# A change to a kernel

A Trainium2 kernel in raw Bass. Each change is traced through the code before it is run; then its result is given, and at the end why.

## The inputs

From the reference program:

~~~python
D_MODEL = 1024
BATCH = 1
SEQ = 256
DEPTH = 2
HEAD_DIM = 64
ROPE_THETA = 10000.0
LN_EPS = 1e-5
A_HEADS = 8
IDX_HEADS = 8
IDX_DIM = 32
DSA_TOPK = 256
DSA_QBLOCK = 128
B_HEADS = 8
B_GROUPS = ((128, 1), (512, 4), (2048, 16))
B_QBLOCK = 128
C_HEADS = 8
MOBA_BLOCK = 256
MOBA_TOPK = 3
MOBA_QCHUNK = 32
N_EXPERTS = 64
N_GROUPS = 8
TOPK_GROUPS = 4
TOP_K = 8
EXPERT_DIM = 256
SHARED_DIM = 256
ROUTED_SCALE = 2.5
ALPHA = (2 * DEPTH) ** 0.25
BETA = (8 * DEPTH) ** -0.25
IN_WIDTHS = (A_HEADS * HEAD_DIM, HEAD_DIM, HEAD_DIM, IDX_HEADS * IDX_DIM, IDX_DIM, IDX_HEADS,
             B_HEADS * HEAD_DIM, B_HEADS * HEAD_DIM, B_HEADS * HEAD_DIM,
             C_HEADS * HEAD_DIM, C_HEADS * HEAD_DIM, C_HEADS * HEAD_DIM,
             D_MODEL, D_MODEL, D_MODEL)
IN_WIDTH = sum(IN_WIDTHS)
kernel_name = 'hybrid_dsa_dilated_moba_moe_block'
F32 = jnp.float32
_drawn_inputs = setup_inputs
def setup_inputs(seed: int = 0) -> dict:
    key = jax.random.key(seed)
    ks = jax.random.split(key, 24)
    D, L = D_MODEL, DEPTH
    nrm = lambda k, shape, s: jax.random.normal(k, shape, F32) * s
    return {
        'x': nrm(ks[0], (BATCH, SEQ, D), 1.0),
        'c': nrm(ks[1], (BATCH, D), 1.0),
        'ada_w': nrm(ks[2], (L, D, 6 * D), 0.1 * D ** -0.5),
        'ada_b': nrm(ks[3], (L, 6 * D), 0.01),
        'w_in': nrm(ks[4], (L, D, IN_WIDTH), D ** -0.5),
        'ik_norm_g': 1.0 + nrm(ks[5], (L, IDX_DIM), 0.02),
        'ik_norm_b': nrm(ks[6], (L, IDX_DIM), 0.02),
        'w_br_a': nrm(ks[7], (L, A_HEADS * HEAD_DIM, D), (A_HEADS * HEAD_DIM) ** -0.5),
        'w_br_b': nrm(ks[8], (L, B_HEADS * HEAD_DIM, D), (B_HEADS * HEAD_DIM) ** -0.5),
        'w_br_c': nrm(ks[9], (L, C_HEADS * HEAD_DIM, D), (C_HEADS * HEAD_DIM) ** -0.5),
        'w_out': nrm(ks[10], (L, D, D), BETA * D ** -0.5),
        'ln1_g': 1.0 + nrm(ks[11], (L, D), 0.02),
        'ln1_b': nrm(ks[12], (L, D), 0.02),
        'w_router': nrm(ks[13], (L, D, N_EXPERTS), D ** -0.5),
        'router_bias': nrm(ks[14], (L, N_EXPERTS), 0.01),
        'w_gate': nrm(ks[15], (L, N_EXPERTS, D, EXPERT_DIM), D ** -0.5),
        'w_up': nrm(ks[16], (L, N_EXPERTS, D, EXPERT_DIM), D ** -0.5),
        'w_down': nrm(ks[17], (L, N_EXPERTS, EXPERT_DIM, D), BETA * EXPERT_DIM ** -0.5),
        'ws_gate': nrm(ks[18], (L, D, SHARED_DIM), D ** -0.5),
        'ws_up': nrm(ks[19], (L, D, SHARED_DIM), D ** -0.5),
        'ws_down': nrm(ks[20], (L, SHARED_DIM, D), BETA * SHARED_DIM ** -0.5),
        'ln2_g': 1.0 + nrm(ks[21], (L, D), 0.02),
        'ln2_b': nrm(ks[22], (L, D), 0.02),
    }
def setup_inputs(seed=0):
    import zlib
    import numpy as np
    out = dict(_drawn_inputs(seed))
    spreads = {}
    factors = {}
    for name, (base, spread) in spreads.items():
        noise = np.random.default_rng([zlib.crc32(name.encode()), seed]).standard_normal(out[name].shape)
        drawn = base * np.exp(spread * noise) if base else spread * noise
        out[name] = __import__('jax').numpy.asarray(drawn.astype(out[name].dtype))
    for name, factor in factors.items():
        out[name] = (out[name] * factor).astype(out[name].dtype)
    return out
~~~

## The kernel

This version passes the check below. Parts that the changes do not touch are left out, as marked.

~~~python
from contextlib import ExitStack
# ... lines 2 to 7 stand in the diff
P = 128
NEG = -1.0e30
SELECTED = -5.0e29
LIMIT = 64
def build(nc, x, cT, ada_w, adaT_b, ada_b, w_in, ik_gb, w_br_a, w_br_b, w_br_c, w_out, ln_gb,
          w_router, router_bias, w_gate, w_up, w_down, ws_gate, ws_up, ws_down,
          ident_c, perm_c, rope_c, ropei_tok_c, mask_c, before_c, slot_c, out):
    L, D, WIN = w_in.shape
    S = x.shape[0]
    E, F = w_gate.shape[1], w_gate.shape[3]
    DH, IH, ID = 64, 8, 32
    KD = D // P
    KF = F // P
    NT = S // P
    SC = 512
# ... lines 23 to 29 left out
    KALL = sum(KEYS)
    A_Q, A_SMALL, B_Q, B_K, B_V, C_Q, C_K, C_V, G_A = 0, 512, 936, 1448, 1960, 2472, 2984, 3496, 4008
# ... lines 32 to 46 stand in the diff
    NP = E // 2
    with ExitStack() as ctx:
        def sb(name, shape, dt=F32):
            return ctx.enter_context(nc.sbuf_tensor(name, shape, dt))
# ... lines 51 to 61 stand in the diff
        ropei_tok = sb("ropei_tok", [P, 2, NT, ID // 2])
        masks = sb("masks", [P, 3, KALL])
# ... lines 64 to 76 stand in the diff
        esum = sb("esum", [P, 4, NT])
        rden = sb("rden", [P, 4, NT])
# ... lines 79 to 90 stand in the diff
        def part(*shape):
# ... lines 92 to 107 left out
        oT = [part(4, S) for _ in range(3)]
# ... lines 109 to 114 left out
        lg = yacc[:].rearrange("p t d -> p (t d)")[:, 0:4 * KALL].rearrange("p (a n) -> p a n", a=4)
        pT = part(2, KALL)
# ... lines 117 to 132 stand in the diff
        ki_done = sb("ki_done", [P, 1])
# ... lines 134 to 143 left out
            (rbias[:].rearrange("p l e -> p (l e)"), router_bias.rearrange("l e -> (l e)").partition_broadcast(P)),
# ... lines 145 to 151 stand in the diff
        wd_free = sem("wd_free")
# ... lines 153 to 156 left out
        acc_ready = sem("acc_ready")
        mod_done = sem("mod_done")
        mod_read = sem("mod_read")
        xT_done = sem("xT_done")
        uT_ready = sem("uT_ready")
# ... lines 162 to 181 left out
        gb_done = sem("gb_done")
        eg_ready = sem("eg_ready")
        merged_done = sem("merged_done")
# ... lines 185 to 187 left out
        norm_done = sem("norm_done")
        router_done = sem("router_done")
# ... lines 190 to 193 left out
        sh_down = sem("sh_down")
# ... lines 195 to 197 left out
        def per_layer(name):
            return [sem(f"{name}{l}") for l in range(L)]
# ... lines 200 to 210 stand in the diff
        pool_chain = sem("pool_chain")
        out_stored = sem("out_stored")
        class Chain:
            def __init__(self, eng, s):
                self.eng, self.s, self.n, self.turn = eng, s, 0, 0
            def __call__(self, ins):
# ... lines 217 to 236 stand in the diff
                    sp.wait_ge(acc_ready, N_ADA * l + j + 1)
                elif kind in rope_at:
# ... lines 239 to 262 stand in the diff
                elif kind in WIN_AT or kind == "gate":
                    c0 = WIN_AT[kind] if kind in WIN_AT else G_A + j * SC
                    w = SMALL if kind == "small" else SC
# ... lines 266 to 274 stand in the diff
                elif kind == "ln":
# ... lines 276 to 287 stand in the diff
                for m, w in enumerate((w_gate, w_up)):
                    sp.dma_start(experts[:, slot, :, m, :],
                                 w[l, bass.ds(e0, 2)].rearrange("e (p k) c -> p e (k c)", k=KD)).then_inc(gu_landed[slot], 16)
                if used is not None:
                    sp.wait_ge(wd_free, used)
# ... lines 293 to 308 stand in the diff
            sp.wait_ge(norm_done, 2 * L)
            sp.dma_start(out.rearrange("(t p) d -> p t d", p=P), xs[:]).then_inc(out_stored, 16)
            sp.wait_ge(out_stored, 16)
        @block.gpsimd
        def _(pool):
# ... lines 314 to 327 left out
        def _(pe):
# ... lines 329 to 336 left out
            def contract(dst, lhs, rhs, n):
# ... lines 338 to 357 stand in the diff
                    pe.wait_ge(rope_done, NROPE * l + r - 1)
# ... lines 359 to 365 stand in the diff
                    for b in range(blocks):
                        if r >= 2:
                            pe.wait_ge(raw_ready, NROPE * l + r - 1)
                        if name == "small" and b == 0:
                            for h in range(2):
                                ins = contract(pb[64 * h:64 * h + 64, r % 2, 0:S], lambda k: w[:, k, 0:DH],
                                               lambda k: uT[:, k, :], KD)
                        else:
# ... lines 374 to 381 stand in the diff
                        for t in range(NT):
# ... lines 383 to 385 left out
                            if g == 0:
                                contract(pb[:, 4 + t, 0:DH], lhs, lambda k: w[:, k, DH:2 * DH], KD)
                                ins = contract(pb[:, 4 + t, DH:DH + ID + IH], lhs, lambda k: w[:, k, 384:384 + ID + IH], KD)
# ... lines 389 to 397 stand in the diff
                pe.wait_ge(kiT_ready, l + 1)
                pe.wait_ge(rope_done, NROPE * (l + 1))
# ... lines 400 to 409 left out
            ORDER = [(br, h) for br in (1, 2, 0) for h in range(8)]
# ... lines 411 to 437 left out
            def attention(l):
                for i in range(HC + 3):
# ... lines 440 to 443 left out
                    if 3 <= i:
# ... lines 445 to 465 stand in the diff
                    for t in range(NT):
# ... lines 467 to 474 stand in the diff
                ins.then_inc(router_done, 1)
# ... lines 476 to 508 left out
            def compact(l):
                for k in range(KD):
                    for t in range(NT):
# ... lines 512 to 525 stand in the diff
                    pe.wait_ge(xg0_ready[l], n)
                    pe.wait_ge(gu_landed[slot], landed)
# ... lines 528 to 534 left out
                def turn(n, read):
# ... lines 536 to 554 stand in the diff
                    pe.wait_ge(hgT_ready[l], n)
                    pe.wait_ge(wd_landed[slot], landed)
# ... lines 557 to 584 left out
            for l in range(L):
                pe.wait_ge(consts_landed, 16 * N_CONSTS)
# ... lines 587 to 596 stand in the diff
                branches(l)
                mix_out(l)
                pe.wait_ge(norm_done, 2 * l + 1)
                transpose_x(2 * l + 1)
                router(l)
                wait_item(pe, l, ("sh_gu", 0))
                w = ring_ap(l, ("sh_gu", 0))
# ... lines 604 to 609 stand in the diff
# ... lines 610 to 615 left out
        def _(act):
            def cp(dst, src):
                return nc.scalar.copy(dst, src)
# ... lines 619 to 622 left out
            def rotary(l, r):
                act.wait_ge(proj_done, NROPE * l + r + 1)
                if r >= 2:
                    act.wait_ge(rope_done, NROPE * l + r - 1)
                cp(raw[:, r % 2, :], pb[:, r % 2, 0:S]).then_inc(raw_ready, 1)
# ... lines 628 to 651 left out
            def all_tokens(l):
                with act.Fori(0, E // 4) as i:
                    for e in range(4):
# ... lines 655 to 657 left out
                        nc.scalar.activation(eh[:], pb[:, 0, :], ACT.Exp, scale=-1.0).then_inc(a_exp[l], 1)
                        if e % 2:
# ... lines 660 to 667 stand in the diff
                def step(i, q, last=False):
                    n = i * 2 + (q + 1)
                    act.wait_ge(gu_free, i * 2 + (NP * l + q + 1))
                    nc.scalar.activation(sig, pb[:, 2, 0:F], ACT.Exp, scale=-1.0).then_inc(sig_ready[l], 1)
                    if not last:
# ... lines 673 to 681 stand in the diff
# ... lines 682 to 685 left out
            for l in range(L):
# ... lines 687 to 710 left out
                for j in range(NGB):
# ... lines 712 to 718 stand in the diff
                act.wait_ge(sh_gu_done, l + 1)
                nc.scalar.activation(eh[:], pb[:, 0, :], ACT.Exp, scale=-1.0).then_inc(sh_exp, 1)
# ... lines 721 to 727 left out
        def _(dve):
# ... lines 729 to 736 left out
            def mod_evacuate(l, j):
                dve.wait_ge(mod_done, N_ADA * l + j + 1)
# ... lines 739 to 776 stand in the diff
            def rotary(l, r):
                q = 2 if r in (5, 6) else 0
                dve.wait_ge(raw_ready, NROPE * l + r + 1)
                if r:
                    dve.wait_ge(rope_done, NROPE * l + r)
                v.tensor_tensor(ropetmp[:, 0, :], raw[:, r % 2, :], rope[:, q, :], ALU.mult)
                dve.wait_ge(perm_done, NROPE * l + r + 1)
                link(v.tensor_tensor(ropetmp[:, 1, :], pb[:, 2 + r % 2, 0:S], rope[:, q + 1, :], ALU.mult))
                v.tensor_tensor(ROPE_DST[r], ropetmp[:, 0, :], ropetmp[:, 1, :], ALU.add).then_inc(rope_done, 1)
            def indexer_keys(l):
                dve.wait_ge(tok_read, NTOK * l + 2)
                for t in range(NT):
                    ins = v.bn_stats(stats[:, t, :], ki_rows[:, t, 0:ID])
                link(ins)
                for t in range(NT):
                    ins = v.bn_aggr(mv[:, t, :], stats[:, t, :])
                link(ins)
                v.tensor_scalar(small[:, 2:4], mv[:, :, 1], EPS, None, ALU.add).then_inc(var_ready, 1)
                dve.wait_ge(rstd_ready, 3 * l + 1)
                kn = ki_tmp
                for t in range(NT):
                    ins = v.tensor_scalar(kn[:, t, :], ki_rows[:, t, 0:ID], mv[:, t, 0:1], small[:, 4 + t:5 + t],
                                          ALU.subtract, ALU.mult)
                link(ins)
                for t in range(NT):
                    ins = v.tensor_tensor(kn[:, t, :], kn[:, t, :], ikgb[:, l, 0, :], ALU.mult)
                link(ins)
                for t in range(NT):
                    ins = v.tensor_tensor(kn[:, t, :], kn[:, t, :], ikgb[:, l, 1, :], ALU.add)
                link(ins)
                H = ID // 2
                x1, x2 = kn[:, :, 0:H], kn[:, :, H:ID]
                v.tensor_tensor(ki_prod[:, 0], x1, ropei_tok[:, 0], ALU.mult)
                v.tensor_tensor(ki_prod[:, 1], x2, ropei_tok[:, 1], ALU.mult)
                v.tensor_tensor(ki_prod[:, 2], x2, ropei_tok[:, 0], ALU.mult)
                link(v.tensor_tensor(ki_prod[:, 3], x1, ropei_tok[:, 1], ALU.mult))
                dst = ki_tok[:, 0:NT * P].rearrange("p (t c i) -> p t c i", t=NT, c=4)
                for c in range(4):
                    v.tensor_tensor(dst[:, :, c, 0:H], ki_prod[:, 0], ki_prod[:, 1], ALU.subtract)
                    ins = v.tensor_tensor(dst[:, :, c, H:ID], ki_prod[:, 2], ki_prod[:, 3], ALU.add)
                link(v.tensor_scalar(wi[:], ki_rows[:, :, ID:ID + IH], float(IH) ** -0.5, None, ALU.mult))
                ins = v.tensor_copy(ki_done[:], wi[:, 0, 0:1])
                ins.then_inc(ki_ready, 1)
# ... lines 820 to 859 left out
            def sigmoid_den(a, link=link):
                link(v.tensor_scalar(a, a, 1.0, None, ALU.add))
                link(v.reciprocal(a, a))
            def merge(l):
# ... lines 864 to 876 stand in the diff
                for t, half in PARTS:
# ... lines 878 to 957 left out
            def all_tokens(l):
# ... lines 959 to 977 left out
                for t, half in PARTS:
                    o = slice(half * 512, half * 512 + 512)
                    ins = v.tensor_tensor(yacc[:, t, o], yacc[:, t, o], g_bc[:, 1, o], ALU.mult)
# ... lines 981 to 989 stand in the diff
# ... lines 990 to 1005 left out
                def step(i, q, turn=0):
# ... lines 1007 to 1010 left out
                    v.tensor_tensor(h_tok, sig, pb[:, 2, F:2 * F], ALU.mult).then_inc(h_tok_ready[l], 1)
                    if turn < NP - 1:
# ... lines 1013 to 1022 stand in the diff
# ... lines 1023 to 1034 left out
                for t, half in PARTS:
                    o = slice(half * 512, half * 512 + 512)
# ... lines 1037 to 1049 stand in the diff
                        logits(l, i)
# ... lines 1051 to 1070 left out
    P, NEG = 128, np.float32(-1.0e30)
    NT = S // P
# ... lines 1073 to 1095 left out
        count = np.zeros(d.shape, np.int64)
# ... lines 1097 to 1103 left out
def kernel(**inputs):
# ... lines 1105 to 1109 left out
    L, D, KD = g["w_in"].shape[0], g["w_in"].shape[1], 8
# ... lines 1111 to 1126 left out
    for name, a in arrays.items():
        a = _np.ascontiguousarray(a)
        given[f"in_{name}"] = a
        args.append(nc.dram_tensor(f"in_{name}", a.shape, _mybir.dt.from_np(a.dtype), kind="ExternalInput").ap())
    args.append(nc.dram_tensor("out_0", g["x"].shape[1:], F32, kind="ExternalOutput").ap())
# ... lines 1132 to 1134 left out
~~~

## The check

Each version is built for the chip and then run in the instruction-level simulator with its race detector on. The run must end, and the outputs must be finite and agree with the reference within bounds. A version can fail by a data race, a semaphore race, a deadlock, NaN or inf, wrong values, a read of memory that it has not written, or a refusal by the build. The simulator fills memory that was never written with NaN and refuses most reads of bytes that still belong to an earlier tile.

## Change 1, to the kernel above

~~~diff
--- before.py
+++ after.py
@@ -2,6 +2,7 @@
 import concourse.bass as bass
 from concourse import mybir
 F32 = mybir.dt.float32
+F32R = mybir.dt.float32r
 ALU = mybir.AluOpType
 ACT = mybir.ActivationFunctionType
 AX = mybir.AxisListType
@@ -32,15 +33,32 @@
     SMALL = B_Q - A_SMALL
     assert WIN == G_A + 3 * D and D == 1024 and NT == 2 and F == 256
     N_ADA = 6 * D // SC
-    RING = 3
-    items = [("ada", j) for j in range(N_ADA)]
-    items += [("qa", 0), ("small", 0), ("qb", 0), ("kb", 0), ("vb", 0), ("qc", 0), ("kc", 0), ("vc", 0)]
-    for br in range(3):
-        items += [("gate", 2 * br), ("br", br), ("gate", 2 * br + 1)]
-    items += [("wout", 0), ("wout", 1), ("ln", 0), ("sh_gu", 0), ("sh_d", 0), ("ln", 1)]
-    NI = len(items)
-    WAVES = {it: n for n, it in enumerate(items)}
-    DMAS_OF = {"sh_gu": 2, "sh_d": 2, "ln": 2}
+    items = [(0, "ada", j) for j in range(4)]
+    for l in range(L):
+        for n, name in enumerate(("qa", "small", "qb", "kb", "vb", "qc", "kc", "vc")):
+            items += [(l, name, 0), (l, "ada", 4 + n)]
+        for n in range(6):
+            items += [(l, "gate", n), (l, "br", n)]
+            if l < L - 1 and n in (1, 2, 3, 4):
+                items.append((l + 1, "ada", n - 1))
+        items += [(l, "wout", 0), (l, "wout", 1), (l, "ln", 0), (l, "sh_gu", 0), (l, "router", 0), (l, "sh_d", 0),
+                  (l, "ln", 1), (l, "scratch", 0)]
+    UNITS, UNIT = 6, KD * F
+    ONE_UNIT = ("br", "ln", "router", "sh_d", "scratch")
+    N_DMAS = {"sh_gu": 2, "ln": 2, "scratch": 0}
+    start, landed, before_in = {}, {}, {}
+    owner, count, pos = [None] * UNITS, [0] * UNITS, 0
+    for it in items:
+        size = 1 if it[1] in ONE_UNIT else 2
+        if pos + size > UNITS:
+            pos = 0
+        start[it] = pos
+        before_in[it] = {owner[u] for u in range(pos, pos + size)} - {None}
+        for u in range(pos, pos + size):
+            owner[u] = it
+        count[pos] += 16 * N_DMAS.get(it[1], 1)
+        landed[it] = count[pos]
+        pos = (pos + size) % UNITS
     WIN_AT = {"qa": A_Q, "small": A_SMALL, "qb": B_Q, "kb": B_K, "vb": B_V, "qc": C_Q, "kc": C_K, "vc": C_V}
     NROPE, NTOK, NIDX, NGB = 23, 6, NT * IH, 3 * KD
     CAP = 64
@@ -51,11 +69,22 @@
         def sem(name):
             return ctx.enter_context(nc.semaphore(name))
         pb = ctx.enter_context(nc.psum_tensor("pb", [P, 8, 512], F32))
-        ring = sb("ring", [P, RING, KD * SC])
+        ring = sb("ring", [P, UNITS * UNIT])
         experts = sb("experts", [P, 2, 2, 3, KD * F])
         xs = sb("xs", [P, NT, D])
-        uT = sb("uT", [P, KD, S])
-        yacc = sb("yacc", [P, NT, D])
+        with ExitStack() as shared:
+            def fp32(name, shape):
+                return shared.enter_context(nc.sbuf_tensor(name, shape, F32))
+            uT = fp32("uT", [P, KD, S])
+            acc = fp32("acc", [P, 2, SC])
+            yacc = fp32("yacc", [P, NT, D])
+            hbuf = fp32("hbuf", [P, 4 * S])
+            eh = fp32("eh", [P, KF * S])
+            sg = fp32("sg", [P, 2, S])
+        u_half = sb("u_half", [P, 2, NT, KD, P], F32R)
+        y_half = sb("y_half", [P, 2, D], F32R)
+        choose = sb("choose", [P, NT, P], F32R)
+        unchoose = sb("unchoose", [P, 2, S], F32R)
         ident = sb("ident", [P, P])
         perm = sb("perm", [P, 2, P])
         rope = sb("rope", [P, 4, S])
@@ -64,13 +93,11 @@
         CAUSAL, DILATED, INDEXED = 0, 1, 2
         ones = sb("ones", [P, P])
         g_bc = sb("g_bc", [P, 2, D])
-        modT = sb("modT", [P, 4, KD])
+        modT = sb("modT", [P, L, 4, KD])
         adaT_bias = sb("adaT_bias", [P, L, 4, KD])
         ikgb = sb("ikgb", [P, L, 2, ID])
         rbias = sb("rbias", [P, L, E])
         silu_c = sb("silu_c", [P, 3, KD])
-        acc = sb("acc", [P, 2, SC])
-        sg = sb("sg", [P, 2, S])
         small = sb("small", [P, 64])
         stats = sb("stats", [P, 4, 6])
         negmax = sb("negmax", [P, 4, NT])
@@ -79,12 +106,12 @@
         gates = sb("gates", [P, NT, E])
         rt = sb("rt", [P, 5, NT, E])
         top8 = sb("top8", [P, NT, 8, 8])
-        hbuf = sb("hbuf", [P, 4 * S])
+        gate_of = sb("gate_of", [P, 1])
         before = sb("before", [P, P])
         slots = sb("slots", [P, CAP])
         place = sb("place", [P, NT, E])
         flag = sb("flag", [P, 1], mybir.dt.int32)
-        eh = sb("eh", [P, KF * S])
+        weigh = sb("weigh", [P, NT, P])
         powc = sb("powc", [P, 2])
         lend = experts[:, 1].rearrange("p e m n -> p (e m n)")
         at = [0]
@@ -117,16 +144,6 @@
         raw = eh[:].rearrange("p (a n) -> p a n", a=2)
         ropetmp = hbuf[:, 512:1024].rearrange("p (a n) -> p a n", a=2)
         hT = hbuf[:, 0:KF * S].rearrange("p (k n) -> p k n", k=KF)
-        u_tok = uT[:].rearrange("p k n -> p (k n)").rearrange("p (t k c) -> p t k c", t=NT, k=KD)
-        yflat = yacc[:].rearrange("p t d -> p (t d)")
-        xg = yflat[:, 0:D].rearrange("p (k s) -> p k s", k=KD)
-        ysb = yflat[:, D:2 * D]
-        h_tok = hbuf[:, 0:F]
-        hgT = hbuf[:, F:2 * F].rearrange("p (k s) -> p k s", k=KF)
-        choose = hbuf[:, 2 * F:3 * F].rearrange("p (t s) -> p t s", t=NT)
-        weigh = hbuf[:, 3 * F:4 * F].rearrange("p (t s) -> p t s", t=NT)
-        weighT = eh[:].rearrange("p (a n) -> p a n", a=2)
-        sig = sg[:, 0, :]
         ki_rows = sb("ki_rows", [P, NT, ID + IH])
         ki_tmp = sb("ki_tmp", [P, NT, ID])
         ki_prod = sb("ki_prod", [P, 4, NT, ID // 2])
@@ -145,7 +162,7 @@
         ]
         N_CONSTS = len(CONST_LOADS)
         consts_landed = sem("consts_landed")
-        ring_landed = [sem(f"ring_landed{i}") for i in range(RING)]
+        ring_landed = [sem(f"ring_landed{u}") for u in range(UNITS)]
         gu_landed = [sem(f"gu_landed{i}") for i in range(2)]
         wd_landed = [sem(f"wd_landed{i}") for i in range(2)]
         gu_free = sem("gu_free")
@@ -200,11 +217,12 @@
         a_gu, a_exp, a_h, a_down, a_yacc, a_chain = (per_layer(n) for n in (
             "all_gu", "all_exp", "all_h", "all_down", "all_yacc", "all_chain"))
         utok_done, utok_ready = per_layer("utok_done"), per_layer("utok_ready")
+        utok_hi = per_layer("utok_hi")
         choose_ready, weigh_ready = per_layer("choose_ready"), per_layer("weigh_ready")
         xg_done, xg0_ready, xg1_ready = per_layer("xg_done"), per_layer("xg0_ready"), per_layer("xg1_ready")
         sig_ready, h_tok_ready = per_layer("sig_ready"), per_layer("h_tok_ready")
-        turned, hgT_ready, weighT_ready = per_layer("turned"), per_layer("hgT_ready"), per_layer("weighT_ready")
-        y0_done, y0_read, y1_read = per_layer("y0_done"), per_layer("y0_read"), per_layer("y1_read")
+        turned, hgT_ready, unchoose_ready = per_layer("turned"), per_layer("hgT_ready"), per_layer("unchoose_ready")
+        y0_done, y_hi, y_ready = per_layer("y0_done"), per_layer("y_hi"), per_layer("y_ready")
         scattered, c_chain = per_layer("scattered"), per_layer("compact_chain")
         yg_ready = sem("yg_ready")
         dve_chain = sem("dve_chain")
@@ -217,20 +235,23 @@
                 ins.then_inc(self.s, 1)
                 self.n += 1
                 self.eng.wait_ge(self.s, self.turn + self.n)
-        def ring_slot(l, item):
-            return (l * NI + WAVES[item]) % RING
         def ring_ap(l, item):
-            return ring[:, ring_slot(l, item)]
-        def dmas_upto(n_global):
-            return sum(DMAS_OF.get(items[n % NI][0], 1) for n in range(n_global % RING, n_global + 1, RING))
+            o = start[(l,) + item] * UNIT
+            return ring[:, o:o + UNIT * (1 if item[0] in ONE_UNIT else 2)]
         def wait_item(eng, l, item):
-            n = l * NI + WAVES[item]
-            eng.wait_ge(ring_landed[n % RING], 16 * dmas_upto(n))
+            eng.wait_ge(ring_landed[start[(l,) + item]], landed[(l,) + item])
+        def scratch(l):
+            a = ring_ap(l, ("scratch", 0))
+            return (a[:, 0:D].rearrange("p (k s) -> p k s", k=KD),
+                    a[:, D:D + F],
+                    a[:, D + F:D + 2 * F],
+                    a[:, D + 2 * F:D + 3 * F].rearrange("p (k s) -> p k s", k=KF),
+                    weigh)
         block = ctx.enter_context(nc.Block())
         @block.sync
         def _(sp):
-            def used(n):
-                l, (kind, j) = n // NI, items[n % NI]
+            def used(item):
+                l, kind, j = item
                 rope_at = {"qa": 4, "qb": 11, "kb": 15, "qc": 19, "kc": 23}
                 tok_at = {"small": 2, "vb": 4, "vc": 6}
                 if kind == "ada":
@@ -239,24 +260,27 @@
                     sp.wait_ge(proj_done, NROPE * l + rope_at[kind])
                 elif kind in tok_at:
                     sp.wait_ge(tok_done, NTOK * l + tok_at[kind])
-                elif kind == "gate":
+                elif kind in ("gate", "br"):
                     sp.wait_ge(gb_done, NGB * l + 4 * (j + 1))
-                elif kind == "br":
-                    sp.wait_ge(gb_done, NGB * l + KD * (j + 1))
                 elif kind == "wout":
                     sp.wait_ge(y_done, 4 * l + 2 * (j + 1))
                 elif kind == "ln":
                     sp.wait_ge(norm_done, 2 * l + j + 1)
                 elif kind == "sh_gu":
                     sp.wait_ge(sh_gu_done, l + 1)
+                elif kind == "router":
+                    sp.wait_ge(router_done, l + 1)
+                elif kind == "sh_d":
+                    sp.wait_ge(sh_down, l + 1)
                 else:
-                    sp.wait_ge(sh_down, l + 1)
-            def load_item(l, m):
-                n = l * NI + m
-                kind, j = items[m]
-                if n >= RING:
-                    used(n - RING)
-                dst, s = ring[:, n % RING], ring_landed[n % RING]
+                    sp.wait_ge(norm_done, 2 * l + 2)
+            def load_item(item):
+                l, kind, j = item
+                if kind == "scratch":
+                    return
+                for it in sorted(before_in[item], key=items.index):
+                    used(it)
+                dst, s = ring_ap(l, (kind, j)), ring_landed[start[item]]
                 if kind == "ada":
                     sp.dma_start(dst.rearrange("p (k c) -> p k c", k=KD),
                                  ada_w[l, :, j * SC:(j + 1) * SC].rearrange("(p k) c -> p k c", k=KD)).then_inc(s, 16)
@@ -266,9 +290,9 @@
                     sp.dma_start(dst.rearrange("p (k c) -> p k c", k=KD)[:, :, 0:w],
                                  w_in[l, :, c0:c0 + w].rearrange("(p k) c -> p k c", k=KD)).then_inc(s, 16)
                 elif kind == "br":
-                    w = (w_br_a, w_br_b, w_br_c)[j]
+                    w, c0 = (w_br_a, w_br_b, w_br_c)[j // 2], (j % 2) * SC
                     sp.dma_start(dst.rearrange("p (b c) -> p b c", b=4),
-                                 w[l].rearrange("(b p) c -> p b c", p=P)).then_inc(s, 16)
+                                 w[l, :, c0:c0 + SC].rearrange("(b p) c -> p b c", p=P)).then_inc(s, 16)
                 elif kind == "wout":
                     sp.dma_start(dst.rearrange("p (k c) -> p k c", k=KD),
                                  w_out[l, :, j * SC:(j + 1) * SC].rearrange("(k p) c -> p k c", p=P)).then_inc(s, 16)
@@ -276,12 +300,12 @@
                     for m in range(2):
                         sp.dma_start(dst[:, m * D:(m + 1) * D], ln_gb[l, j, m].partition_broadcast(P)).then_inc(s, 16)
                 elif kind == "sh_gu":
-                    sp.dma_start(dst[:, 0:KD * F], ws_gate[l].rearrange("(p k) c -> p (k c)", k=KD)).then_inc(s, 16)
-                    sp.dma_start(dst[:, KD * F:2 * KD * F], ws_up[l].rearrange("(p k) c -> p (k c)", k=KD)).then_inc(s, 16)
+                    for m, w in enumerate((ws_gate, ws_up)):
+                        sp.dma_start(dst[:, m * UNIT:(m + 1) * UNIT], w[l].rearrange("(p k) c -> p (k c)", k=KD)).then_inc(s, 16)
+                elif kind == "sh_d":
+                    sp.dma_start(dst, ws_down[l].rearrange("(p k) c -> p (k c)", k=KF)).then_inc(s, 16)
                 else:
-                    sp.dma_start(dst[:, 0:KF * D], ws_down[l].rearrange("(p k) c -> p (k c)", k=KF)).then_inc(s, 16)
-                    sp.dma_start(dst[:, KF * D:KF * D + KD * E],
-                                 w_router[l].rearrange("(p k) c -> p (k c)", k=KD)).then_inc(s, 16)
+                    sp.dma_start(dst[:, 0:KD * E], w_router[l].rearrange("(p k) c -> p (k c)", k=KD)).then_inc(s, 16)
             def load_pair(l, slot, e0, used=None):
                 if used is not None:
                     sp.wait_ge(gu_free, used)
@@ -293,16 +317,21 @@
                 sp.dma_start(experts[:, slot, :, 2, :],
                              w_down[l, bass.ds(e0, 2)].rearrange("e (p k) c -> p e (k c)", k=KF)).then_inc(wd_landed[slot], 16)
             EARLY = 2
+            at = 0
             for l in range(L):
-                for m in range(EARLY if l else 0, NI):
-                    load_item(l, m)
-                    if items[m] == ("vc", 0):
+                end = items.index((l, "scratch", 0))
+                while at < end:
+                    load_item(items[at])
+                    if items[at] == (l, "ada", 10):
                         load_pair(l, 0, 0, NP * l if l else None)
+                    at += 1
+                at += 1
                 sp.wait_ge(y_done, 4 * (l + 1))
                 load_pair(l, 1, 2)
                 if l < L - 1:
-                    for m in range(EARLY):
-                        load_item(l + 1, m)
+                    for _ in range(EARLY):
+                        load_item(items[at])
+                        at += 1
                 with sp.Fori(1, NP // 2) as i:
                     for slot in range(2):
                         load_pair(l, slot, i * 4 + 2 * slot, i * 2 + (NP * l + slot - 1))
@@ -338,20 +367,20 @@
                 for k in range(n):
                     ins = mm(dst, lhs(k), rhs(k), start=(k == 0), stop=(k == n - 1))
                 return ins
-            def modulation(l):
-                for j in range(N_ADA):
-                    pe.wait_ge(acc_ready, N_ADA * l + j + 1)
-                    if j >= 2:
-                        pe.wait_ge(mod_read, N_ADA * l + j - 1)
-                    if j // 2 in (2, 5):
-                        ins = mm(pb[:, 5 + j % 2, :], ones[:], acc[:, j % 2, :], start=True, stop=True)
-                    else:
-                        q = (0, 1, None, 2, 3)[j // 2]
-                        h = 64 * (j % 2)
-                        for k in range(KD):
-                            ins = mm(pb[h:h + 64, 7, q * KD + k:q * KD + k + 1], acc[:, j % 2, k::KD], ones[:, 0:1],
-                                     start=True, stop=True)
-                    ins.then_inc(mod_done, 1)
+            def modulation(l, j):
+                a = N_ADA * l + j
+                pe.wait_ge(acc_ready, a + 1)
+                if a >= 2:
+                    pe.wait_ge(mod_read, a if j in (5, 11) else a - 1)
+                if j // 2 in (2, 5):
+                    ins = mm(pb[:, 6, :], ones[:], acc[:, j % 2, :], start=True, stop=True)
+                else:
+                    q = (0, 1, None, 2, 3)[j // 2]
+                    h = 64 * (j % 2)
+                    for k in range(KD):
+                        ins = mm(pb[h:h + 64, 7, q * KD + k:q * KD + k + 1], acc[:, j % 2, k::KD], ones[:, 0:1],
+                                 start=True, stop=True)
+                ins.then_inc(mod_done, 1)
             def rotate_half(r, l):
                 pe.wait_ge(raw_ready, NROPE * l + r + 1)
                 if r >= 2:
@@ -359,7 +388,7 @@
                 mm(pb[:, 2 + r % 2, 0:S], perm[:, 1 if r in (5, 6) else 0, :], raw[:, r % 2, :], start=True, stop=True)\
                     .then_inc(perm_done, 1)
             def projections(l):
-                r = 0
+                r = turned_upto = 0
                 for name, blocks in (("qa", 4), ("small", 3), ("qb", 4), ("kb", 4), ("vb", 0), ("qc", 4), ("kc", 4), ("vc", 0)):
                     wait_item(pe, l, (name, 0))
                     w = ring_ap(l, (name, 0)).rearrange("p (k c) -> p k c", k=KD)
@@ -374,8 +403,9 @@
                             c0 = b * P if name != "small" else 2 * DH + (b - 1) * P
                             ins = contract(pb[:, r % 2, 0:S], lambda k: w[:, k, c0:c0 + P], lambda k: uT[:, k, :], KD)
                         ins.then_inc(proj_done, 1)
-                        if r:
+                        if turned_upto < r:
                             rotate_half(r - 1, l)
+                            turned_upto = r
                         r += 1
                     if name in ("small", "vb", "vc"):
                         g = ("small", "vb", "vc").index(name)
@@ -389,9 +419,14 @@
                             else:
                                 ins = contract(pb[:, 4 + t, :], lhs, lambda k: w[:, k, :], KD)
                             ins.then_inc(tok_done, 1)
-                rotate_half(r - 1, l)
+                            if turned_upto < r:
+                                rotate_half(r - 1, l)
+                                turned_upto = r
+                    for j in {"small": (4,), "qb": (5,), "kb": (6,), "vb": (7,), "qc": (8,), "kc": (9,), "vc": (10, 11)}.get(name, ()):
+                        modulation(l, j)
             def indexer(l):
                 pe.wait_ge(ki_ready, l + 1)
+                pe.wait_ge(mod_read, N_ADA * (l + 1))
                 for t in range(NT):
                     ins = nc.tensor.transpose(pb[:, 6, t * P:(t + 1) * P], ki_tok[:, t * P:(t + 1) * P], ident[:])
                 ins.then_inc(kiT_done, 1)
@@ -445,21 +480,23 @@
                         values(l, i - 3)
             def branches(l):
                 pe.wait_ge(o_read, HC // 2 * (l + 1))
-                for br in range(3):
-                    wait_item(pe, l, ("br", br))
-                    wb = ring_ap(l, ("br", br)).rearrange("p (b c) -> p b c", b=4)
-                    for k in range(KD):
-                        j = br * KD + k
-                        if k % 4 == 0:
-                            wait_item(pe, l, ("gate", 2 * br + k // 4))
-                        wg = ring_ap(l, ("gate", 2 * br + k // 4)).rearrange("p (k c) -> p k c", k=KD)
-                        if j >= 2:
-                            pe.wait_ge(merged_done, NGB * l + j - 1)
-                        contract(pb[:, 2 + j % 2, 0:S], lambda b: wb[:, b, k * P:(k + 1) * P], lambda b: oT[br][:, b, :], 4)
-                        contract(pb[:, j % 2, 0:S], lambda q: wg[:, q, (k % 4) * P:(k % 4 + 1) * P],
-                                 lambda q: uT[:, q, :], KD).then_inc(gb_done, 1)
+                for j in range(NGB):
+                    br, k, n = j // KD, j % KD, j // 4
+                    if j % 4 == 0:
+                        wait_item(pe, l, ("gate", n))
+                        wait_item(pe, l, ("br", n))
+                        wg = ring_ap(l, ("gate", n)).rearrange("p (k c) -> p k c", k=KD)
+                        wb = ring_ap(l, ("br", n)).rearrange("p (b c) -> p b c", b=4)
+                    if j >= 2:
+                        pe.wait_ge(merged_done, NGB * l + j - 1)
+                    c = slice((k % 4) * P, (k % 4 + 1) * P)
+                    contract(pb[:, 2 + j % 2, 0:S], lambda b: wb[:, b, c], lambda b: oT[br][:, b, :], 4)
+                    contract(pb[:, j % 2, 0:S], lambda q: wg[:, q, c], lambda q: uT[:, q, :], KD).then_inc(gb_done, 1)
+                    if l < L - 1 and j in (9, 14, 19, 23):
+                        modulation(l + 1, (9, 14, 19, 23).index(j))
             def mix_out(l):
                 pe.wait_ge(merged_done, NGB * (l + 1))
+                pe.wait_ge(mod_read, min(N_ADA * (l + 1) + 4, N_ADA * L))
                 for half in range(2):
                     wait_item(pe, l, ("wout", half))
                     w = ring_ap(l, ("wout", half)).rearrange("p (k c) -> p k c", k=KD)
@@ -467,8 +504,8 @@
                         contract(pb[:, 4 + 2 * half + t, :], lambda k: mergedT[:, k, t * P:(t + 1) * P],
                                  lambda k: w[:, k, :], KD).then_inc(y_done, 1)
             def router(l):
-                wait_item(pe, l, ("sh_d", 0))
-                w = ring_ap(l, ("sh_d", 0))[:, KF * D:KF * D + KD * E].rearrange("p (k c) -> p k c", k=KD)
+                wait_item(pe, l, ("router", 0))
+                w = ring_ap(l, ("router", 0))[:, 0:KD * E].rearrange("p (k c) -> p k c", k=KD)
                 pe.wait_ge(uT_ready, 2 * KD * (l + 1))
                 for t in range(NT):
                     ins = contract(pb[:, 2, t * E:(t + 1) * E], lambda k: uT[:, k, t * P:(t + 1) * P], lambda k: w[:, k, :], KD)
@@ -512,14 +549,15 @@
                         o = (k % 4) * P
                         ins = nc.tensor.transpose(pb[:, 2 * t + k // 4, o:o + P], uT[:, k, t * P:(t + 1) * P], ident[:])
                 ins.then_inc(utok_done[l], 1)
-                pe.wait_ge(utok_ready[l], 2)
+                pe.wait_ge(utok_ready[l], NT)
+                xg, _, h_tok, hgT, weigh = scratch(l)
                 def gather(n, read):
                     pe.wait_ge(choose_ready[l], n)
                     for k in range(KD):
                         if read is not None and k % 4 == 0:
-                            pe.wait_ge((y0_read, y1_read)[k // 4][l], read)
-                        ins = contract(pb[:, k // 4, (k % 4) * P:(k % 4 + 1) * P], lambda t: u_tok[:, t, k, :],
-                                       lambda t: choose[:, t, :], NT)
+                            pe.wait_ge(y_ready[l], read * 2 - 1 + k // 4)
+                        ins = contract(pb[:, k // 4, (k % 4) * P:(k % 4 + 1) * P], lambda n: u_half[:, n % 2, n // 2, k, :],
+                                       lambda n: choose[:, n // 2, :], 2 * NT)
                         if k % 4 == 3:
                             ins.then_inc(xg_done[l], 1)
                 def up(n, slot, landed):
@@ -536,19 +574,21 @@
                     pe.wait_ge(h_tok_ready[l], n)
                     pe.wait_ge(weigh_ready[l], n)
                     if read is not None:
-                        pe.wait_ge(weighT_ready[l], read)
+                        pe.wait_ge(unchoose_ready[l], read)
                     for k in range(KF):
                         nc.tensor.transpose(pb[:, 3, k * P:(k + 1) * P], h_tok[:, k::KF], ident[:])
                     for t in range(NT):
                         ins = nc.tensor.transpose(pb[:, 3, S + t * P:S + (t + 1) * P], weigh[:, t, :], ident[:])
                     ins.then_inc(turned[l], 1)
                 def scatter(n, parity, last=False):
-                    pe.wait_ge(weighT_ready[l], n)
+                    pe.wait_ge(unchoose_ready[l], n)
                     for half in range(2):
-                        pe.wait_ge((y0_read, y1_read)[half][l], n)
+                        pe.wait_ge(y_ready[l], n * 2 - 1 + half)
                         for t in range(NT):
-                            ins = mm(pb[:, 4 + 2 * half + t, :], weighT[:, parity, t * P:(t + 1) * P],
-                                     ysb[:, half * 512:(half + 1) * 512], start=False, stop=True, skip_group_check=True)
+                            for part in range(2):
+                                ins = mm(pb[:, 4 + 2 * half + t, :], unchoose[:, parity, t * P:(t + 1) * P],
+                                         y_half[:, part, half * 512:(half + 1) * 512], start=False, stop=True,
+                                         skip_group_check=True)
                     if last:
                         ins.then_inc(scattered[l], 1)
                 def down_pair(n, slot, landed, bank_read):
@@ -587,10 +627,11 @@
                 pe.wait_ge(ones_ready, 1)
                 if l:
                     pe.wait_ge(norm_done, 2 * l)
-                modulation(l)
+                if l == 0:
+                    for j in range(4):
+                        modulation(0, j)
                 transpose_x(2 * l)
                 pe.wait_ge(uT_ready, KD * (2 * l + 1))
-                pe.wait_ge(mod_read, N_ADA * (l + 1))
                 projections(l)
                 indexer(l)
                 attention(l)
@@ -604,6 +645,7 @@
                 gate_up(w[:, 0:KD * F].rearrange("p (k c) -> p k c", k=KD),
                         w[:, KD * F:2 * KD * F].rearrange("p (k c) -> p k c", k=KD), sh_gu_done)
                 pe.wait_ge(sh_h, l + 1)
+                wait_item(pe, l, ("sh_d", 0))
                 down(ring_ap(l, ("sh_d", 0))[:, 0:KF * D].rearrange("p (k c) -> p k c", k=KF), sh_down)
                 places(l)
                 pe.wait_ge(flag_ready, l + 1)
@@ -660,8 +702,11 @@
                             act.wait_ge(a_down[l], i * 4 + (e + 1))
                             act.sem_inc(wd_free, 1)
             def compact(l):
+                xg, sig, _, hgT, _ = scratch(l)
                 act.wait_ge(utok_done[l], 1)
-                cp(u_tok[:, 0].rearrange("p k c -> p (k c)"), pb[:, 0:2, :].rearrange("p b n -> p (b n)")).then_inc(utok_ready[l], 1)
+                for t in range(NT):
+                    cp(u_half[:, 0, t].rearrange("p k c -> p (k c)"), pb[:, 2 * t:2 * t + 2, :].rearrange("p b n -> p (b n)"))\
+                        .then_inc(utok_hi[l], 1)
                 def gathered(n):
                     act.wait_ge(xg_done[l], n * 2 - 1)
                     cp(xg[:, 0:4, :].rearrange("p k s -> p (k s)"), pb[:, 0, :]).then_inc(xg0_ready[l], 1)
@@ -673,9 +718,12 @@
                         gathered(n + 1)
                     act.wait_ge(turned[l], n)
                     cp(hgT.rearrange("p k s -> p (k s)"), pb[:, 3, 0:F]).then_inc(hgT_ready[l], 1)
-                    cp(weighT[:, q % 2, :], pb[:, 3, F:2 * F]).then_inc(weighT_ready[l], 1)
-                    act.wait_ge(y0_done[l], n)
-                    cp(ysb[:, 0:512], pb[:, 0, :]).then_inc(y0_read[l], 1)
+                    for half in range(2):
+                        act.wait_ge(*((wd_free, i * 2 + (NP * l + q + 1)) if half else (y0_done[l], n)))
+                        if not half:
+                            act.wait_ge(unchoose_ready[l], n)
+                        nc.scalar.mul(y_half[:, 0, half * 512:(half + 1) * 512], pb[:, half, :], gate_of[:, 0:1])\
+                            .then_inc(y_hi[l], 1)
                 gathered(1)
                 step(0, 0)
                 with act.Fori(0, (NP - 4) // 2) as i:
@@ -712,7 +760,7 @@
                     act.wait_ge(gb_done, NGB * l + j + 1)
                     if j >= 2:
                         act.wait_ge(merged_done, NGB * l + j - 1)
-                    nc.scalar.activation(sg[:, j % 2, :], pb[:, j % 2, 0:S], ACT.Exp, scale=-1.0).then_inc(eg_ready, 1)
+                    nc.scalar.activation(sg[:, j % 2, :], pb[:, j % 2, 0:S], ACT.Sigmoid).then_inc(eg_ready, 1)
                 act.wait_ge(router_done, l + 1)
                 nc.scalar.activation(rt[:, 0, :, :], pb[:, 2, 0:NT * E].rearrange("p (t e) -> p t e", t=NT), ACT.Exp,
                                      scale=-1.0).then_inc(er_ready, 1)
@@ -739,38 +787,33 @@
                 piece, half = j // 2, j % 2
                 if piece in (2, 5):
                     q = (piece - 2) // 3
-                    if piece == 2 and half == 0:
+                    if j == 4:
                         dve.wait_ge(gbias_landed, 32 * (l + 1))
                     a = g_bc[:, q, half * SC:(half + 1) * SC]
-                    v.scalar_tensor_tensor(a, pb[:, 5 + half, :], 1.0, a, ALU.add, ALU.add).then_inc(mod_read, 1)
+                    v.scalar_tensor_tensor(a, pb[:, 6, :], 1.0, a, ALU.add, ALU.add).then_inc(mod_read, 1)
                 else:
                     q = (0, 1, None, 2, 3)[piece]
                     h = slice(64 * half, 64 * half + 64)
-                    v.scalar_tensor_tensor(modT[h, q, :], pb[h, 7, q * KD:(q + 1) * KD], float(q % 2),
+                    v.scalar_tensor_tensor(modT[h, l, q, :], pb[h, 7, q * KD:(q + 1) * KD], float(q % 2),
                                            adaT_bias[h, l, q, :], ALU.add, ALU.add).then_inc(mod_read, 1)
-            def modulation(l):
-                for j in range(N_ADA):
-                    wait_item(dve, l, ("ada", j))
-                    w = ring_ap(l, ("ada", j)).rearrange("p (k c) -> p k c", k=KD)
-                    if j >= 2:
-                        dve.wait_ge(mod_done, N_ADA * l + j - 1)
-                    a = acc[:, j % 2, :]
-                    link(v.tensor_scalar(a, w[:, 0, :], silu_c[:, 1, 0:1], None, ALU.mult))
-                    for k in range(1, KD):
-                        ins = v.scalar_tensor_tensor(a, w[:, k, :], silu_c[:, 1, k:k + 1], a, ALU.mult, ALU.add)
-                        if k < KD - 1:
-                            link(ins)
-                    ins.then_inc(acc_ready, 1)
-                    if j:
-                        mod_evacuate(l, j - 1)
-                mod_evacuate(l, N_ADA - 1)
-                dve.wait_ge(mod_read, N_ADA * (l + 1))
+            def modulation(l, j):
+                wait_item(dve, l, ("ada", j))
+                w = ring_ap(l, ("ada", j)).rearrange("p (k c) -> p k c", k=KD)
+                if N_ADA * l + j >= 2:
+                    dve.wait_ge(mod_done, N_ADA * l + j - 1)
+                a = acc[:, j % 2, :]
+                link(v.tensor_scalar(a, w[:, 0, :], silu_c[:, 1, 0:1], None, ALU.mult))
+                for k in range(1, KD):
+                    ins = v.scalar_tensor_tensor(a, w[:, k, :], silu_c[:, 1, k:k + 1], a, ALU.mult, ALU.add)
+                    if k < KD - 1:
+                        link(ins)
+                ins.then_inc(acc_ready, 1)
             def modulate(n):
                 for k in range(KD):
                     dve.wait_ge(xT_done, KD // 2 * n + k // 2 + 1)
                     q = 2 * (n % 2)
-                    v.tensor_scalar(uT[:, k, :], pb[:, k // 2, (k % 2) * S:(k % 2 + 1) * S], modT[:, q + 1, k:k + 1],
-                                    modT[:, q, k:k + 1], ALU.mult, ALU.add).then_inc(uT_ready, 1)
+                    v.tensor_scalar(uT[:, k, :], pb[:, k // 2, (k % 2) * S:(k % 2 + 1) * S], modT[:, n // 2, q + 1, k:k + 1],
+                                    modT[:, n // 2, q, k:k + 1], ALU.mult, ALU.add).then_inc(uT_ready, 1)
             ROPE_DST = [qT[0][:, b, :] for b in range(4)] + [kT[0][:, 0, :]] + [qiT[:, b, :] for b in range(2)]
             for br in (1, 2):
                 ROPE_DST += [qT[br][:, b, :] for b in range(4)] + [kT[br][:, b, :] for b in range(4)]
@@ -864,13 +907,19 @@
                 for j in range(NGB):
                     dve.wait_ge(eg_ready, NGB * l + j + 1)
                     a = sg[:, j % 2, :]
-                    sigmoid_den(a)
                     m = mergedT[:, j % KD, :]
                     if j < KD:
                         v.tensor_tensor(m, a, pb[:, 2 + j % 2, 0:S], ALU.mult).then_inc(merged_done, 1)
                     else:
                         link(v.tensor_tensor(a, a, pb[:, 2 + j % 2, 0:S], ALU.mult))
                         v.tensor_tensor(m, m, a, ALU.add).then_inc(merged_done, 1)
+                    if l < L - 1 and j in (7, 12, 17, 22):
+                        n = (7, 12, 17, 22).index(j)
+                        modulation(l + 1, n)
+                        if n:
+                            mod_evacuate(l + 1, n - 1)
+                if l < L - 1:
+                    mod_evacuate(l + 1, 3)
                 dve.wait_ge(merged_done, NGB * (l + 1))
             PARTS = [(t, half) for half in range(2) for t in range(NT)]
             def norm(n, weighted=False):
@@ -981,9 +1030,12 @@
                 ins.then_inc(yg_ready, 1)
             def compact(l):
                 link = Chain(dve, c_chain[l])
-                dve.wait_ge(utok_done[l], 1)
-                v.tensor_copy(u_tok[:, 1].rearrange("p k c -> p (k c)"), pb[:, 2:4, :].rearrange("p b n -> p (b n)"))\
-                    .then_inc(utok_ready[l], 1)
+                xg, sig, h_tok, _, weigh = scratch(l)
+                for t in range(NT):
+                    dve.wait_ge(utok_hi[l], t + 1)
+                    v.tensor_tensor(u_half[:, 1, t].rearrange("p k c -> p (k c)"),
+                                    pb[:, 2 * t:2 * t + 2, :].rearrange("p b n -> p (b n)"),
+                                    u_half[:, 0, t].bitcast(F32).rearrange("p k c -> p (k c)"), ALU.subtract).then_inc(utok_ready[l], 1)
                 def choice(e0, gathered):
                     if gathered is not None:
                         dve.wait_ge(xg_done[l], gathered)
@@ -1013,10 +1065,16 @@
                         gathered(n + 1)
                     if turn < NP - 2:
                         choice(e0 + 4, None)
+                    dve.wait_ge(hgT_ready[l], n)
+                    v.tensor_reduce(gate_of[:], pb[:, 3, F:2 * F], AX.X, ALU.add)
+                    v.tensor_scalar(unchoose[:, q % 2, :], pb[:, 3, F:2 * F], 0.0, None, ALU.is_gt).then_inc(unchoose_ready[l], 1)
                     if turn < NP - 1:
                         weights(e0 + 2, n)
-                    dve.wait_ge(wd_free, i * 2 + (NP * l + q + 1))
-                    v.tensor_copy(ysb[:, 512:1024], pb[:, 1, :]).then_inc(y1_read[l], 1)
+                    for half in range(2):
+                        dve.wait_ge(y_hi[l], i * 4 + (2 * q + half + 1))
+                        o = slice(half * 512, (half + 1) * 512)
+                        v.scalar_tensor_tensor(y_half[:, 1, o], pb[:, half, :], gate_of[:, 0:1], y_half[:, 0, o].bitcast(F32),
+                                               ALU.mult, ALU.subtract).then_inc(y_ready[l], 1)
                 choice(0, None)
                 weights(0, None)
                 gathered(1)
@@ -1037,13 +1095,25 @@
                     ins = v.tensor_tensor(yacc[:, t, o], pb[:, 4 + 2 * half + t, :], g_bc[:, 1, o], ALU.mult)
                 ins.then_inc(yg_ready, 1)
             for l in range(L):
-                modulation(l)
+                if l == 0:
+                    for j in range(4):
+                        modulation(0, j)
+                        if j:
+                            mod_evacuate(0, j - 1)
+                    mod_evacuate(0, 3)
+                    dve.wait_ge(mod_read, 4)
                 modulate(2 * l)
-                for r in range(7):
-                    rotary(l, r)
-                indexer_keys(l)
-                for r in range(7, NROPE):
-                    rotary(l, r)
+                r = 0
+                for n, (blocks, evacuated) in enumerate(((4, ()), (3, (4,)), (4, (5,)), (4, (6,)), (0, (7,)), (4, (8,)), (4, (9,)),
+                                                         (0, (10, 11)))):
+                    for _ in range(blocks):
+                        rotary(l, r)
+                        r += 1
+                    modulation(l, 4 + n)
+                    if n == 1:
+                        indexer_keys(l)
+                    for j in evacuated:
+                        mod_evacuate(l, j)
                 indexer(l)
                 for i in range(HC + 1):
                     if i < HC:
~~~

### Trace

1. Hunks, in order.
- F32R is defined.
- The three-slot `ring` becomes six units of `UNIT = KD * F`, with per-item `start`, `landed` and `before_in`.
- `uT`, `acc`, `yacc`, `hbuf`, `eh`, `sg` move into an inner `ExitStack`. After it come `u_half`, `y_half`, `choose`, `unchoose` (F32R), then `ident`, `perm`, `rope` and the rest. `modT` gains a layer axis; `gate_of` and `weigh` are added.
- The old views are removed; `scratch(l)` gives `xg`, `sig`, `h_tok`, `hgT` inside a ring unit, plus `weigh`.
- Semaphores: `utok_hi`, `unchoose_ready`, `y_hi`, `y_ready`; six `ring_landed`.
- SP: `used`, `load_item` and the load loop per item.
- PE: modulation per item, spread through projections and branches; gather over `2 * NT` passes; scatter over two parts; `router` as its own item.
- ACT: `u_half` high part, `y_half` high part, Sigmoid in merge.
- DVE: modulation interleaved, low parts by subtraction, `unchoose` and `gate_of`.

2. Ring packing. ada0 to ada3 of layer 0 take units 0-1, 2-3, 4-5, 0-1, counts 16, 16, 16, 32. Then qa takes 2-3, ada4 4-5, small 0-1, ada5 2-3. The small load has `before_in` = {ada3}. Its wait is the `ada` branch, on a later-stage count than ada3's mod accumulation (`acc_ready` 4), so it is the right reader. At the layer's end each two-unit item that does not fit resets `pos` to 0; `before_in` lists owners by unit, so mixed sizes are covered. `landed` is cumulative per starting unit, and an item in a unit reaches a later load only after `used`. The counts agree.

3. Does modulation interleaving deadlock? PE runs `modulation(l, 4)` after small, needing `mod_read` 3 (layer 0, a = 4), already 4 from the prologue. DVE produces ada4 after four rotaries, ada5 after three more with `mod_done` >= 4, also met, then `indexer_keys` and evacuates 4 (`mod_done` 5, given after small). PE j = 5 needs `mod_read` 5: supplied. j = 6 needs 5; j = 11 needs 11, and DVE evacuates 10 before 11 in the last entry. ada6 on DVE needs `mod_done` 5. The last rotation of a group no longer waits for the next projection: after small, `rotate_half(r - 1, l)` runs once `tok_done` is given, so DVE's seventh rotary can finish before ada5. No cycle appears.

4. Next-layer modulation: DVE at j = 7, 12, 17, 22, PE after j = 9, 14, 19, 23. PE at j = 9 has `gb_done` issued, needs `acc_ready` 13, which DVE gives after merging j = 7. `mix_out` waits `mod_read` 16 at layer 0, `min(28, 24)` = 24 at layer 1. Banks 6 and 7 are therefore read before `wout` writes them. This closes.

5. Aliased memory: the inner stack closes after six tensors, so the later tensors take those bytes. In bytes per partition from the base X after `xs`:
`uT` 8*256*4 = 8192, X+0 to 8192; `acc` 4096, to 12288; `yacc` 8192, to 20480; `hbuf` 4096, to 24576; `eh` 2*256*4 = 2048, to 26624; `sg` 2*256*4 = 2048, to 28672.
Second set: `u_half` 2*2*8*128*4 = 16384, to 16384; `y_half` 8192, to 24576; `choose` 1024, to 25600; `unchoose` 2*256*4 = 2048, to 27648.
The second set ends 1024 bytes before the first. All are whole multiples of 32, so no padding fills the gap.

6. What lies in 27648 to 28672? The next `sb` calls are `ident` ([P, P], 512 bytes: 27648 to 28160) and `perm` ([P, 2, P], 1024 bytes: 28160 to 29184). `sg[:, 1, :]` occupies 26624 + 1024 = 27648 to 28672. So it covers all of `ident` and exactly `perm[:, 0, :]`. `weigh`, 2*128*4 = 1024 bytes, is allocated much later, so it does not fill this place.

7. Is `sg[:, 1]` written while those constants are live? ACT in layer 0: `nc.scalar.activation(sg[:, j % 2, :], pb[:, j % 2, 0:S], ACT.Sigmoid)`; j = 1 writes row 1, as does every odd j to 23. DVE then does `v.tensor_tensor(a, a, ...)` on the same row for j >= 8. The constants are loaded once: PE waits `16 * N_CONSTS`, and no load inside the layer loop renews them.

8. Is this a race? The ACT write at j = 1 waits `gb_done` 2, which PE gives after its `consts_landed` wait and after `o_read`, hence after attention's transposes. Later ident readers follow `norm_done`, which comes after the merge through `eg_ready` and `merged_done`. Thus the overwrite is ordered on both sides among the printed lines; it is a steady corruption.

9. Who reads the ruined bytes? `transpose_x(2 * l + 1)` and `compact`'s `nc.tensor.transpose(..., ident[:])` use ident; the Trainium skill's TensorE page gives a transpose as `in.T @ identity`. Even were the identity operand ignored in simulation, layer 1's `rotate_half` is a plain `mm` with `perm[:, 0, :]` for most r, now holding sigmoid-times-branch numbers of j = 23. The rotated q and k of layer 1 are then arbitrary but finite.

10. Other overlaps. `u_half[:, 0, 0]` at 0 to 4096 lies on `uT`, read by the transposes; ACT waits `utok_done`, incremented on the last transpose. DVE's low part waits `utok_hi`, which also separates ACT and DVE on banks 0-1 and 2-3. `yacc` is written again from PSUM after the experts. `choose` and `unchoose` lie on `eh` and `sg[:, 0]`, both spent by then. These close on the printed lines.

11. Expert loop. DVE reads bank 3 after `hgT_ready`, ACT's last read there; PE's next transposes wait `unchoose_ready`. `y_hi` counts 2q + half + 1 with 4 per two-step trip: first 1, 2, then 3, 4, then 5, 6; matches ACT's two increments a step. ACT reads `gate_of` after `unchoose_ready`, which follows the reduce on the in-order DVE queue. The page on VectorE warns that program order does not make data visible, but `gate_of` is read on DVE only after `y_hi`, which follows the later instruction's semaphore. Each `tensor_tensor` has one PSUM input, and F32R operands are paired with F32R.

12. Weighing: the overwrite of `ident` and `perm[:, 0]` happens on every schedule, is ordered, and involves finite data that has been written. A refusal for foreign bytes or a race report is possible but less supported. The forecast is finite outputs that disagree with the reference.

Verdict before the run: it gives wrong values (chance of passing: 6 in 100).

### Result

The version read memory that it had not written, or went out of bounds.

~~~text
RuntimeError: Attempt to read data for sbuf tensor ident (id: 19) accessed memory that's potentially conflicting with
  - sg (line 77, 
~~~

## Trying a fix

Steps 5 and 6 found it: the message, cut after line 77, which belongs to `sg`, names `ident` (id 19), whose 27648 to 28160 lie inside `sg[:, 1, :]`. The missing 1024 bytes can go to a tenant dead while `sg` is in use; `weigh` fits exactly and adds no space.

~~~diff
--- before.py
+++ after.py
@@ -86,4 +86,5 @@
         choose = sb("choose", [P, NT, P], F32R)
         unchoose = sb("unchoose", [P, 2, S], F32R)
+        weigh = sb("weigh", [P, NT, P])
         ident = sb("ident", [P, P])
         perm = sb("perm", [P, 2, P])
@@ -112,5 +113,4 @@
         place = sb("place", [P, NT, E])
         flag = sb("flag", [P, 1], mybir.dt.int32)
-        weigh = sb("weigh", [P, NT, P])
         powc = sb("powc", [P, 2])
         lend = experts[:, 1].rearrange("p e m n -> p (e m n)")
~~~

With `weigh` at 27648 to 28672 the second set ends where `sg` ends, so `ident` and both rows of `perm` are clear, and the total stays equal. `weigh` is written in `compact`, after DVE has merged the last odd row, and layer 1 rewrites that row only after PE's transposes of `weigh`. The new sharing looks ordered. The remaining risk is a second fault in the ring or the expert loop that the early stop hid. Chance of passing: 85 in 100.

The patched version deadlocked.

~~~text
DeadlockException: Deadlock detected!
simulate(): machine quiescent with 43 timeline(s) still parked — deadlock:
  core 0 I-152: parked on SemWait { wait: SyncWait { sync_type: semaphore, id: 148, ant_name: Some("norm_done"), wait_mode: sem_ge_imm, wait_value: Some(2), wait_reg: None }, receive_overhead_ns: 0 }
  core 0 I-2030: parked on DeviceAcquire { device: Engine { engine: PE, component: WAIT_STAGE }, role: OTHER, parts: DeviceParts { mask: 65535, mode: 0 } }
  core 0 I-2030: parked on SemWait { wait: SyncWait { sync_type: semaphore, id: 107, ant_name: Some("gu_landed0"), wait_mode: sem_ge_reg, wait_value: None, wait_reg: Some("PE_tmp_2027") }, receive_overhead_ns: 29 }
  core 0 I-2031: parked on DeviceAcquire { device: Engine { engine: PE, component: WAIT_STAGE }, role: OTHER, parts: DeviceParts { mask: 65535, mode: 0 } }
[cut]
~~~

### A second try, on top of the first

The refusal over `ident` is gone, so the first cause held; it hid a deadlock. The printed part of the message, which is cut, has I-152 at `norm_done` 2 and PE's I-2030 at `gu_landed0`. Counting `items`, layer 0 ends with `sh_gu` in units 3-4, `router` in 5, `sh_d` in 0, `ln` 1 in 1, `scratch` in 2. Layer 1's `qa` takes 3-4; its `ada` 4 does not fit at 5 and takes 0-1, so `before_in` holds `ln` 1, whose `used` waits `norm_done` 2. The unchanged `EARLY = 2` now issues that load before the `Fori` over pairs. SP likely is I-152: the final norm needs experts whose pairs SP loads only afterwards. A repair must keep that wait behind the pair loads; `EARLY = 1` does so, leaving the packing and every count alone.

~~~diff
--- before.py
+++ after.py
@@ -317,5 +317,5 @@
                 sp.dma_start(experts[:, slot, :, 2, :],
                              w_down[l, bass.ds(e0, 2)].rearrange("e (p k) c -> p e (k c)", k=KF)).then_inc(wd_landed[slot], 16)
-            EARLY = 2
+            EARLY = 1
             at = 0
             for l in range(L):
~~~

Only `qa` of layer 1 is loaded early. Its units 3-4 belonged to `sh_gu`, so it waits `sh_gu_done` 1, which PE gives before the expert loop. `ada` 4 follows the pair loads, and `at` carries on from it. Layer 1's own packing has `ln` 1 evict `ln` 0 in unit 4, at `norm_done` 3, before the experts, so no such cycle returns. Values and races of the expert loop are still unproved by a run. Chance of passing: 86 in 100.

The patched version passed the check.

The pass confirms both repairs together; the first hunk alone deadlocked, the second was not run without the first, and the patched version was not run on a chip. They cure the faults: `weigh` keeps `ident` and `perm` clear of `sg`, and the wait for `norm_done` 2 follows the pair loads. Given up is the early issue of layer 1's `ada` 4. A packing that keeps that item off the units of `ln` 1 and of `scratch`, whose `used` waits for the same `norm_done` 2, is another place to mend.

## Why change 1 failed

Two rules decide. The check refuses most reads of bytes that still belong to another tile; before the change every tensor here had bytes of its own, so the constants, loaded once, stayed intact.

The second rule is that of an in-order issuer: SP must not wait for an event that depends on loads it issues only later. Before the change, with `RING = 3`, the two early loads of layer 1 took over the slots of `sh_gu` and `sh_d`, both spent before the experts finish. The slot of `ln` 1 came third, after the pair loop. The new packing moved that wait to the second early load, while `EARLY` stayed 2.

A chip would be harmed by the overlay: the Trainium skill's TensorE page makes a transpose a matmul with identity, and layer 1's rotation multiplies by `perm[:, 0]`. The circular wait lies in the program's own semaphores, so it does not depend on the simulator.

The trace in hindsight. Steps 5 to 9 reached the overlap; step 12 chose the wrong failure. It called a refusal for foreign bytes "less supported", though the check names such a read as refused, and that stops the run before any comparison of values.

Step 2 places the wait for `ada` 3 on a later-stage count than `acc_ready` 4; the `ada` branch of `used` waits for `acc_ready` 4 itself, which is enough. It judged "The counts agree" after packing only as far as layer 0's `ada` 5, the load that follows `small`. The counts do agree, but the item whose reader comes last sits at the end of the layer, so the packing had to be carried over the boundary and set against the order in which SP issues its loads. Step 3's "No cycle appears" covered modulation alone. The second run, with the overlay mended, showed the deadlock.

To carry over. When buffers are overlaid by closing an inner allocation scope, add up both sets in bytes: if the second set is shorter, the next long-lived tensors lie on the first. When a ring is repacked, carry the packing across the layer boundary and check that no load issued early waits for work that needs a load issued later.
